# A change to a kernel

A Trainium2 kernel in raw Bass. Each change is traced through the code before it is run; then its result is given, and at the end why.

## The inputs

From the reference program:

~~~python
D_MODEL = 1024
BATCH = 1
SEQ = 256
DEPTH = 2
CHUNK = 64
Q_BLOCK = 128
HEAD_DIM = 64
N_HEADS_FOX = 6
N_HEADS_SB = 5
N_HEADS_DSA = 5
W_FOX = N_HEADS_FOX * HEAD_DIM
W_SB = N_HEADS_SB * HEAD_DIM
W_DSA = N_HEADS_DSA * HEAD_DIM
KV_LATENT = 128
N_IDX_HEADS = 4
IDX_DIM = 64
TOPK_MAX = 256
ROPE_THETA = 500000.0
ROPE_DIM = HEAD_DIM // 4
D_FF = 2816
N_BRANCH = 3
EPS = 1e-6
D_IN = 3 * W_FOX + N_HEADS_FOX + 3 * W_SB + W_DSA + KV_LATENT + N_IDX_HEADS * IDX_DIM + IDX_DIM + N_IDX_HEADS + N_BRANCH * D_MODEL
GRID_W = 64
CTX_LEN = 256
N_MOD = 9
NA_HEADS = 8
NA_HEAD_DIM = 64
NA_WIDTH = NA_HEADS * NA_HEAD_DIM
NA_KH = 8
NA_KW = 16
POOL_WINDOWS = (2, 4, 8, 16)
POOL_GROUPS = len(POOL_WINDOWS)
POOL_WIDTH = D_MODEL - NA_WIDTH
POOL_GROUP_DIM = POOL_WIDTH // POOL_GROUPS
EVEN_IN_WIDTH = 3 * NA_WIDTH + POOL_WIDTH
EVEN_MIX_WIDTH = NA_WIDTH + POOL_WIDTH
CONV_WIDTH = D_MODEL
CONV_K = 3
N_EVEN = (DEPTH + 1) // 2
N_ODD = DEPTH // 2
RMS_EPS = 1e-6
NEG_INF = -1e30
def setup_inputs(seed=0):
    out = dict(first_inputs(seed))
    for name, value in second_inputs(seed + 1).items():
        if name != "x":
            out[name + "_2"] = value
    return out
def setup_inputs(seed=0):
    import zlib
    import numpy as np
    out = dict(_drawn_inputs(seed))
    spreads = {}
    factors = {'g_kv_latent': 6.521,
     'g_idx_k': 2.759,
     'g_ffn2': 3.691,
     'mod_b_2': 3.161,
     'norm_g_2': 3.961,
     'na_rpb_2': 8.0,
     'final_g_2': 2.828}
    for name, (base, spread) in spreads.items():
        noise = np.random.default_rng([zlib.crc32(name.encode()), seed]).standard_normal(out[name].shape)
        drawn = base * np.exp(spread * noise) if base else spread * noise
        out[name] = jnp.asarray(drawn.astype(out[name].dtype))
    for name, factor in factors.items():
        out[name] = (out[name] * factor).astype(out[name].dtype)
    return out
~~~

## The kernel

This version passes the check below. Parts that the changes do not touch are left out, as marked.

~~~python
from contextlib import ExitStack
import concourse.bass as bass
import numpy as np
from concourse import mybir
ALU = mybir.AluOpType
ACT = mybir.ActivationFunctionType
F32 = mybir.dt.float32
F32R = mybir.dt.float32r
AX_X = mybir.AxisListType.X
P = 128
SEQ = 256
NB = SEQ // P
D = 1024
DC = D // P
# ... lines 15 to 24 left out
NEG = -1e30
UNIT = 2048
RING = 3
QA, KA, VA, FA = 0, 384, 768, 1152
QB, KB, VB = 1158, 1478, 1798
QC, CKV, QI, KI, WI, GATES = 2118, 2438, 2566, 2822, 2886, 2890
NPJ = GATES
NA_H = 8
NMOD = 9
# ... lines 34 to 41 stand in the diff
def constants():
    i = np.arange(P)
    parts = []
    def add(name, a):
        a = np.asarray(a, np.float32)
        full = np.zeros((P, a.shape[1]), np.float32)
        full[:a.shape[0]] = a
        at = sum(p.shape[1] for p in parts)
# ... lines 50 to 55 stand in the diff
    add("before", i[:, None] < i[None, :])
    add("after", i[:, None] > i[None, :])
    add("flip8", 8.0 * np.kron(np.eye(2), np.eye(64)[::-1]))
    k = np.arange(SEQ)
    for b in range(NB):
        q = b * P + i
        add(f"chunks{b}", np.where(k[None, :(b + 1) * P] // CHUNK > q[:, None] // CHUNK, NEG, 0.0))
    col = np.arange(64)
    start = np.clip(col - 8, 0, 64 - 16)
    ok = (col[None, :] >= start[:, None]) & (col[None, :] < start[:, None] + 16)
    add("window", np.tile(np.where(ok, 0.0, NEG), (2, 1)))
    pos = np.arange(SEQ, dtype=np.float32)
    inv = np.float32(500000.0) ** (-np.arange(0, 16, 2, dtype=np.float32) / np.float32(16))
    ang = (pos[:, None] * inv[None, :].astype(np.float32)).astype(np.float32)
    for name, f in (("cos", np.cos), ("sin", np.sin)):
        t = f(ang).astype(np.float32).reshape(NB, P, 8)
        add(name, t.transpose(1, 0, 2).reshape(P, NB * 8))
    return np.concatenate(parts, 1)
def pool_matrices():
    t = np.arange(SEQ)
    out = np.zeros((P, 4, NB, SEQ), np.float32)
    for g, w in enumerate((2, 4, 8, 16)):
        lo, hi = np.clip(t - w // 2, 0, SEQ), np.clip(t - w // 2 + w, 0, SEQ)
        s = np.arange(SEQ)
        a = ((s[:, None] >= lo[None]) & (s[:, None] < hi[None])) / (hi - lo)[None].astype(np.float64)
        a = (a - (s[:, None] == t[None])).astype(np.float32)
# ... lines 82 to 84 left out
def program(nc, t, out):
    with ExitStack() as ctx:
        made = {}
        def sem(name):
            if name not in made:
                made[name] = ctx.enter_context(nc.semaphore(name))
            return made[name]
        def sb(name, shape, dt=F32):
            return ctx.enter_context(nc.sbuf_tensor(name, shape, dt))
        ps = ctx.enter_context(nc.psum_tensor("ps", [P, 8, 512], F32))
# ... lines 95 to 97 left out
        X = sb("X", [P, NB, D])
        C = sb("C", [P, NB, D])
# ... lines 100 to 103 left out
        cst = sb("cst", [P, NCST])
        W0 = 5120
        arena = sb("arena", [P, W0 + 2 * NPJ + 6 * 1024])
        NV = P * len(t["vector_chunks"])
        vec = sb("vec", [P, NV])
        small = sb("small", [P, 512])
# ... lines 110 to 116 stand in the diff
            return cst[0:rows, at:at + n]
        ident, ones = cc("ident"), cc("ones").broadcast_to([P, P])
        xn = arena[:, 0:2048].rearrange("p (b d) -> p b d", b=NB)
        hf = arena[:, 2048:4096].rearrange("p (c t) -> p c t", c=DC)
        sg = arena[:, 4096:4608].rearrange("p (b f) -> p b f", b=NB)
        av = arena[:, 4608:5120].rearrange("p (b f) -> p b f", b=NB)
        PJ = arena[:, W0:W0 + 2 * NPJ].rearrange("p (b n) -> p b n", b=NB)
        GT = arena[:, W0 + 2 * NPJ:].rearrange("p (b n) -> p b n", b=NB)
        TT = arena[:, 0:20 * 256].rearrange("p (c t) -> p c t", c=20)
# ... lines 126 to 128 left out
        units = []
        pool_units = []
        def add_unit(*parts):
            units.append(parts)
            return len(units) - 1
        def kn1(w, row0, rows, n0, n):
            return w[row0:row0 + rows, n0:n0 + n]
        def kn(w, k0, nk, n0, n):
            return w[k0 * P:(k0 + nk) * P, n0:n0 + n].rearrange("(c p) n -> p c n", p=P)
        phases = []
        def phase(kind, **kw):
            phases.append(dict(kind=kind, **kw))
        x_writes = [0, 0]
        def ffn(w_gu, w_down, x, rstd=None, gate=None):
            u0 = len(units)
            units.extend([None] * (3 * GROUPS))
            phase("ffn", u0=u0, gu=w_gu, down=w_down, x=x, rstd=rstd, gate=gate,
                  f=sum(p["kind"] == "ffn" for p in phases))
            x_writes[x is C] += NB
        def norm(x, gain, shift=None):
            k = sum(p["kind"] == "norm" for p in phases)
            phase("norm", x=x, gain=gain, shift=shift, writes=x_writes[x is C], k=k)
            return rst[:, 2 * k:2 * k + 2] if shift is None else None
        def wide_group(w, n0, n, evac):
            us = []
            for k0 in (0, 4):
                u = add_unit((kn(w, k0, 4, n0, n), 0, 4, n, P))
                us.append((u, [(k0 + c, P, c * n) for c in range(4)]))
            return us, n, evac
        rst = small[:, 464:492]
        scrap = small[:, 492:493]
        eps = small[:, 493:494]
        unit_rms = [work[:, 3584 + b * P:3584 + (b + 1) * P] for b in range(NB)]
        def vcols(name, k):
            r = VEC_ROWS[name] + k
# ... lines 164 to 170 stand in the diff
                    if part == 0:
                        n0, n, ev = next(groups)
                    j, c = divmod(part, 4)
                    if c == 0:
                        u = add_unit((kn(w, 4 * j, 4, n0, n), 0, 4, n, P))
                        if n == 512:
                            pool_units.append(u)
                    out.append(("part", u, j, c, n, ev))
# ... lines 179 to 186 stand in the diff
        for l in range(DEPTH):
            rstd = norm(X, vcols("g_ffn1", l * DC))
            ffn(t["w_ffn1_gu"][l], t["w_ffn1_down"][l], X, rstd)
            rstd = norm(X, vcols("g_mix", l * DC))
            w = t["w_in"][l]
            def projected(n0, n1, *more):
                return wide_group(w, n0, n1 - n0, ("copy", [PJ[:, b, n0:n1] for b in range(NB)], *more))
            phase("dense", groups=[projected(*ends) for ends in PJ_FIRST], rstd=rstd, after_norm=True, conditions=l == 0, later=True)
# ... lines 195 to 202 stand in the diff
            phase("turn", src=[[PJ[:, b, at + c:at + min(c + P, n)] for b in range(NB)]
                               for at, n in ((QA, HF * HD), (QB, HS * HD), (QC, HX * HD)) for c in range(0, n, P)])
            gs = []
            for n0 in (0, 512):
                for r, (name, rows) in enumerate((("w_up_fox", HF * HD), ("w_up_sb", HS * HD), ("w_up_dsa", HX * HD))):
                    w = t[name][l]
                    full = rows // P
                    parts = [(kn(w, 0, full, n0, 512), 0, full, 512, P)]
                    ks = [(3 * r + c, P, c * 512) for c in range(full)]
                    if rows % P:
                        parts.append((kn1(w, full * P, rows % P, n0, 512), full * 512, 1, 512, rows % P))
                        ks.append((3 * r + full, rows % P, full * 512))
                    gs.append(([(add_unit(*parts), ks)], 512, ("merge", r, n0)))
            phase("dense", groups=gs)
            phase("turn", src=[[C[:, b, k * P:(k + 1) * P] for b in range(NB)] for k in range(DC)])
            c_read = len(phases)
            phase("dense", groups=[wide_group(t["w_out"][l], n0, 512, ("add", n0)) for n0 in (0, 512)])
# ... lines 220 to 222 left out
        phases[-1]["gains"] = [0]
        phase("final", second=False, x=X, writes=x_writes[0])
        x_writes[0] += NB
        def mcols(l, j, s):
            return modc[:, l, j * DC:(j + 1) * DC, s]
        for l in range(DEPTH):
            norm(X, mcols(l, 1, 0), mcols(l, 0, 0))
            ffn(t["ffn_w13_2"][l, 0], t["ffn_w2_2"][l, 0], X, gate=(2, l, 0))
            if l == 0:
                norm(C, mcols(l, 1, 1), mcols(l, 0, 1))
                ffn(t["ffn_w13_2"][l, 0], t["ffn_w2_2"][l, 0], C, gate=(2, l, 1))
            norm(X, mcols(l, 4, 0), mcols(l, 3, 0))
            if l == 0:
                w = t["even_w_in_2"][0]
                phase("dense", after_norm=True,
                      groups=[wide_group(w, n0, 512, ("copy", [PJ[:, b, n0:n0 + 512] for b in range(NB)]))
                              for n0 in range(0, 2048, 512)])
                norm(C, mcols(l, 4, 1), mcols(l, 3, 1))
                c_read = len(phases)
                phase("dense", after_norm=True,
# ... lines 243 to 249 stand in the diff
                                   for k in range(4)])
                wo = t["even_w_out_2"][0]
            else:
                w = t["conv_w_in_2"][0]
                phase("dense", after_norm=True,
                      groups=[wide_group(w, n0, 512, ("copy", [GT[:, b, n0:n0 + 512] for b in range(NB)]))
                              for n0 in range(0, 3072, 512)])
                phase("conv")
                wo = t["conv_w_out_2"][0]
            phase("dense", gate=(5, l, 0), groups=[wide_group(wo, n0, 512, ("addgate", n0)) for n0 in (0, 512)])
            x_writes[0] += NB
            norm(X, mcols(l, 7, 0), mcols(l, 6, 0))
            ffn(t["ffn_w13_2"][l, 1], t["ffn_w2_2"][l, 1], X, gate=(8, l, 0))
            if l == 0:
                phases[-1]["gains"] = [1]
        phase("final", second=True, x=X, writes=x_writes[0])
        NU = len(units)
# ... lines 267 to 273 stand in the diff
            if ph["kind"] == "beside":
                inside = ph
            if ph["kind"] == "beside_end":
                ph["pieces"] = inside["pieces"]
                u = inside["end"]
                continue
            if ph["kind"] == "ffn":
                u = ph["u0"] + 3 * GROUPS
            elif "groups" in ph:
                u = ph["groups"][-1][0][-1][0] + 1
        def close_phase(e, eng):
            eng.drain().then_inc(sem(f"phases_{e}"), 1)
        def open_phase(e, eng, n):
            if n and not phases[n]["kind"] in ("norm", "ffn", "final") and not phases[n].get("after_norm"):
# ... lines 288 to 290 left out
        def ahead(pace, kind):
            return pace[kind][0] if kind == "latent" else pace[kind]
# ... lines 293 to 298 left out
        def turned_copier(eng, take, copy, read, turned="heads_turned"):
            def copy_turned(src, odd, first=0):
                behind = 0
                for m in range(0, len(src), 2):
                    behind += 1
                    if odd is None or (m // 2) % 2 == odd:
                        take(turned, behind)
                        behind = 0
                        for j, blocks in enumerate(src[m:m + 2]):
                            rows = blocks[0].shape[-1]
                            i = copy(TT[0:rows, first + m + j, :], ps[0:rows, (m // 2) % 4, j * SEQ:(j + 1) * SEQ])
                        i.then_inc(sem(read), 1)
                if behind:
                    take(turned, behind)
            return copy_turned
        def linker(eng, name):
            n = [0]
            def link(i):
                n[0] += 1
                i.then_inc(sem(name), 1)
                eng.wait_ge(sem(name), n[0])
            return link
        def regions(u):
            return [(P, 0, UNIT)] if units[u] is None else [(rows, at, at + c * n) for _, at, c, n, rows in units[u]]
        def raw_count(u):
            return sum(2 if units[v] is None else len(units[v]) for v in range(u % RING, u + 1, RING))
        def reads_before(n):
            return sum(len(p["groups"]) for p in phases[:n]
                       if p["kind"] == "dense" and p["groups"][0][2][0] not in ("add", "addgate"))
# ... lines 328 to 335 left out
        def wait_lo(eng, u, lead=0):
            eng.wait_ge(s_lo, lead * RING + (u + 1))
            if u in pool_units:
                eng.wait_ge(s_lo_pool, pool_units.index(u) + 1)
# ... lines 340 to 353 left out
        class Beside:
# ... lines 355 to 358 left out
            def item(self, n):
# ... lines 360 to 365 left out
        def written(eng, ph, b):
            if ph["writes"]:
                eng.wait_ge(sem("c_written" if ph["x"] is C else "x_written"), ph["writes"] - NB + b + 1)
# ... lines 369 to 398 left out
        def softmax_items():
            items = []
            for h in range(HF):
                for b in range(NB):
                    n = (b + 1) * P
                    adds = [(ident, cc("causal"), b * P, P),
                            (ident[0:HF, h:h + 1].broadcast_to([HF, P]), csT[:, 0:n], 0, n)]
                    items.append(dict(q=TT[rows_of(h), h // 2, b * P:(b + 1) * P],
# ... lines 407 to 409 left out
            for h in range(HX):
                for b in range(NB):
                    n = (b + 1) * P
                    items.append(dict(q=TT[rows_of(h), 12 + h // 2, b * P:(b + 1) * P],
                                      k=[(TT[rows_of(h), 15, 0:n], 0, n)],
                                      adds=[(ident, score_add[:, b, 0:n], 0, n)], n=n,
# ... lines 416 to 418 left out
        def near_items():
            items = []
            for h in range(NA_H):
                for b in range(NB):
                    items.append(dict(q=TT[rows_of(h), h // 2, b * P:(b + 1) * P],
                                      k=[(TT[rows_of(h), 4 + h // 2, :], 0, SEQ), (TT[rows_of(h), 8 + h // 2, :], SEQ, SEQ)],
                                      adds=[(cc("flip8"), near_bias[2 * h + b], 0, SEQ), (ident, cc("window").unsqueeze(1).broadcast_to([P, 4, 64]), 0, SEQ)],
# ... lines 426 to 430 left out
        def rest_chunks():
            out = []
            for at, n in ((QA, 384), (KA, 384), (QB, 320), (KB, 320)):
                for c in range(0, n, P):
                    out.append([PJ[:, b, at + c:at + min(c + P, n)] for b in range(NB)])
            return out
        def index_chunks():
            out = [[PJ[:, b, QC + c:QC + min(c + P, HX * HD)] for b in range(NB)] for c in range(0, HX * HD, P)]
            dup = work[:, 0:512].rearrange("p (j b n) -> p j b n", j=2, b=NB)
            out.append([dup[:, 0, b, :] for b in range(NB)])
            out += [[PJ[:, b, QI + c:QI + c + P] for b in range(NB)] for c in (0, P)]
            out.append([dup[:, 1, b, :] for b in range(NB)])
# ... lines 443 to 449 left out
        sb_l1 = [work[:, SBW * (3 + j):SBW * (4 + j)] for j in range(2)]
        sb_ls = [work[:, SBW * (5 + j):SBW * (6 + j)] for j in range(2)]
        sb_a = [work[:, at:at + SBW] for at in (SBW * 7, 3584)]
        pool_out = [work[:, 512 + j * SEQ:512 + (j + 1) * SEQ] for j in range(2)]
        conv_in = [work[:, j * 512:j * 512 + SEQ + 2] for j in range(2)]
        conv_y = [work[:, 1024 + j * SEQ:1024 + (j + 1) * SEQ] for j in range(2)]
# ... lines 456 to 462 stand in the diff
        def _(sp):
            sp.dma_start(cst[:], t["consts"]).then_inc(sem("consts_in"), 16)
            sp.dma_start(X[:], t["x"][0].rearrange("(b p) d -> p b d", p=P)).then_inc(sem("x_in"), 16)
            for src, chunk, row in t["vectors"]:
                sp.dma_start(work[row:row + src.shape[0], chunk * P:(chunk + 1) * P], src).then_inc(sem("vectors_in"), 16)
            def free(u, lead=0):
                if u >= RING or not isinstance(lead, int):
                    wait_lo(sp, u - RING, lead)
            def load(u):
                free(u)
                for src, at, c, n, rows in units[u]:
                    dst = raw[0:rows, u % RING, at:at + c * n]
                    if c > 1:
                        dst = dst.rearrange("p (c n) -> p c n", c=c)
                    sp.dma_start(dst, src).then_inc(s_raw[u % RING], 16)
            begun = [0]
            def begin(u):
                while begun[0] <= u:
# ... lines 481 to 489 stand in the diff
                dst = raw[:, u % RING, :].rearrange("p (c s n) -> p c s n", c=4, s=2)
                for s in range(2):
                    sp.dma_start(dst[:, :, s, :], src[:, 4 * h:4 * h + 4, s, bass.ds(g0, GW)]).then_inc(s_raw[u % RING], 16)
            def load_down(ph, u, r0, lead=0):
                free(u, lead)
                for c in range(2):
                    sp.dma_start(raw[:, u % RING, c * D:(c + 1) * D],
                                 ph["down"][bass.ds(r0 + c * P, P), :]).then_inc(s_raw[u % RING], 16)
            for ph in phases:
                if ph["kind"] == "ffn":
# ... lines 500 to 507 left out
                    with sp.Fori(1, GROUPS - 1) as i:
# ... lines 509 to 511 left out
                elif "groups" in ph:
                    for us, _, _ in ph["groups"]:
                        for u, _ in us:
                            begin(u)
                elif ph["kind"] == "beside":
                    for o in ("pe", "act", "dve"):
                        if ph["after"]:
                            sp.wait_ge(sem(f"phases_{o}"), ph["after"])
                    begin(ph["first"] + 1)
                    for what, m, *p in ph["pieces"]:
# ... lines 522 to 527 stand in the diff
        @block.gpsimd
        def _(pool):
            def bcast(src):
                return src.partition_broadcast(P)
            def through(n):
                for o in ("pe", "act", "dve"):
                    pool.wait_ge(sem(f"phases_{o}"), n)
            for n, ph in enumerate(phases):
                if ph["kind"] == "beside_end":
                    for what, u, *p in ph["pieces"]:
# ... lines 538 to 542 left out
                elif ph["kind"] == "prepare":
# ... lines 544 to 549 left out
                elif ph["kind"] == "final":
                    through(n - 1)
                    pool.dma_start(gB, bcast(t["final_g_2" if ph["second"] else "g_final"])).then_inc(sem("g_in"), 16)
                    if not ph["second"]:
                        pool.dma_start(C[:], t["ctx_2"][0].rearrange("(b p) d -> p b d", p=P)).then_inc(sem("g_in"), 16)
                elif ph["kind"] == "near_turn":
                    through(n - 3)
                    rpb = t["na_rpb_2"]
                    for m in range(16):
                        h, b = m // 2, m % 2
                        for r in range(2):
                            rq = 2 * b + r
                            at = (h * 15 + 7 - rq) * 31 + 15 - 63
                            src = bass.AP(rpb.tensor, at, [[1, 64], [31, 4], [1, 64]])
                            pool.dma_start(near_bias[m][64 * r:64 * r + 64, :].rearrange("p (k c) -> p k c", k=4),
                                           src).then_inc(sem("near_in"), 16)
# ... lines 566 to 569 left out
        def _(pe):
            take = taker(pe)
            def mm(o, lhsT, rhs, first=True, last=True):
                return nc.tensor.matmul(o, lhsT, rhs, start=first, stop=last)
            def three(o, lh, ll, wh, wl, first, last):
                mm(o, lh, wh, first, False)
                mm(o, ll, wh, False, False)
                return mm(o, lh, wl, False, last)
            def turn(chunks, done, freed):
                for m, blocks in enumerate(chunks):
# ... lines 580 to 582 left out
                    for b, src in enumerate(blocks):
                        w = src.shape[-1]
                        i = nc.tensor.transpose(ps[0:w, bank, (m % 2) * SEQ + b * P:(m % 2) * SEQ + (b + 1) * P], src, ident)
# ... lines 586 to 595 left out
            def part(u, j, c, n, ev):
# ... lines 597 to 605 left out
                if c == 3:
                    i.then_inc(s_used, 1)
                    if j:
                        taken.append(1)
            def mod(m):
                total, turned = beside.banks
# ... lines 612 to 620 stand in the diff
                total, turned = beside.banks
# ... lines 622 to 628 stand in the diff
            def run_items(items, places=()):
                N = len(items)
                for n in range(N + 2):
                    if n < N:
                        it = items[n]
                        S = ps[:, n % 2, :]
                        for m, (k, at, w) in enumerate(it["k"]):
                            mine = [a for a in it["adds"] if at <= a[2] < at + w]
                            i = mm(S[:, at:at + w], it["q"], k, True, not mine)
# ... lines 638 to 640 left out
                    if 1 <= n <= N:
# ... lines 642 to 644 left out
                        for c in range(it["n"] // P):
                            i = nc.tensor.transpose(T[:, c * P:(c + 1) * P], prob[(n - 1) % 2][:, c * P:(c + 1) * P], ident)
                        i.then_inc(sem("item_turned"), 1)
                    if n >= 2:
# ... lines 649 to 652 left out
                        nk = it["n"] // P
                        for c in range(nk):
                            i = mm(it["y"], probT[n % 2][:, c * P:(c + 1) * P], it["v"][c], c == 0, c == nk - 1)
                        i.then_inc(sem("item_pv"), 1)
                    beside.item(n)
            def gate_rows(ph, half, bank):
                j, l, st = ph["gate"]
                for k in range(4):
                    i = mm(ps[:, bank, k * P:(k + 1) * P],
                           modc[:, l, j * DC + half * 4 + k, st:st + 1].broadcast_to([P, P]), ident)
                i.then_inc(sem("gate_turned"), 1)
            def dense(ph, nx, nb):
                gs = ph["groups"]
                waits = gs[0][2][0] not in ("add", "addgate")
                if ph.get("gate"):
                    for half in range(2):
                        gate_rows(ph, half, 4 + half)
                for g, (us, w, ev) in enumerate(gs):
# ... lines 671 to 673 left out
                    def part(u, ks, blocks):
                        wait_lo(pe, u)
                        r = u % RING
                        for kc, rows, at in ks:
                            first = u == us[0][0] and kc == ks[0][0]
                            last = u == us[-1][0] and kc == ks[-1][0]
                            for b in blocks:
                                i = three(ps[:, bank + b, 0:w], HThi[0:rows, kc, b * P:(b + 1) * P],
                                          HTlo[0:rows, kc, b * P:(b + 1) * P],
# ... lines 683 to 705 left out
                if waits and not ph.get("later"):
                    for _ in range(min(2, len(gs))):
                        take("group_read")
            def norm_turn(ph, b):
# ... lines 710 to 714 left out
                for half in range(2):
                    for k in range(4):
                        o = ps[:, 4 + 2 * b + half, k * P:(k + 1) * P]
                        src = ph["x"][:, b, (4 * half + k) * P:(4 * half + k + 1) * P]
                        i = nc.tensor.transpose(o, src, ident) if plain else mm(o, src, unit_rms[b])
                    i.then_inc(sem("h_turned" if plain or half else "h_scaled"), 1)
            def ffn(ph, nx, nb):
# ... lines 722 to 743 left out
                def down(u, b, c, own, first=False, last=False):
                    for h in range(2):
                        at = c * D + h * 512
                        i = three(ps[:, 4 + 2 * b + h, :], AT[own][0][:, c, b * P:(b + 1) * P], AT[own][1][:, c, b * P:(b + 1) * P],
                                  whi[:, u % RING, at:at + 512], wlo[:, u % RING, at:at + 512], first, last)
# ... lines 749 to 752 left out
                def step(lead, first):
# ... lines 754 to 757 left out
                    for c in range(2):
                        for b in range(NB):
                            i = down(u0 + 4, b, c, 0, first and c == 0)
# ... lines 761 to 791 left out
                if nx and nx["shift"] is None:
# ... lines 793 to 795 left out
                if ph["gate"]:
                    take("gate_read")
            pe.wait_ge(sem("consts_in"), 16)
            pe.wait_ge(sem("vectors_in"), 16 * len(t["vectors"]))
            for c, rows in enumerate(t["vector_chunks"]):
                i = nc.tensor.transpose(ps[:, c, 0:rows], work[0:rows, c * P:(c + 1) * P], ident[0:rows, 0:rows])
# ... lines 802 to 808 stand in the diff
                    take("vectors_copied")
                nb = phases[n - 1] if n and phases[n - 1]["kind"] == "norm" and phases[n - 1]["shift"] is not None else None
                if kind == "norm":
                    plain = ph["shift"] is None
                    for b in range(1 if follows(n - 1) and plain else 0, NB if plain else 1):
                        norm_turn(ph, b)
                elif kind == "turn":
                    turn(ph["src"], "turned", ("turned_read", "turned_read"))
# ... lines 817 to 826 left out
                elif kind == "prepare":
                    beside.go(beside.pace["prepare"])
                elif kind == "latent":
                    take("group_read", 2)
                    for b in range(NB):
                        i = nc.tensor.transpose(ps[:, 0, b * P:(b + 1) * P], PJ[:, b, CKV:CKV + P], ident)
                    i.then_inc(sem("latent_turned"), 1)
                    beside.go(beside.pace["latent"][1])
                    take("latent_copied")
                    for b in range(NB):
                        i = mm(ps[:, 1, b * P:(b + 1) * P], work[:, 512 + b * P:512 + (b + 1) * P], w_kv)
                    i.then_inc(sem("latent_up"), 1)
                elif kind == "turn_index":
                    turn(index_chunks(), "heads_turned", ("heads_read_dve", "heads_read_act"))
                elif kind == "index":
                    for b in range(NB):
                        n_k = (b + 1) * P
                        for h in range(HI):
                            i = mm(ps[:, 2 * b + h % 2, (h // 2) * SEQ:(h // 2) * SEQ + n_k],
                                   TT[rows_of(h), 16 + h // 2, b * P:(b + 1) * P], TT[rows_of(h), 18, 0:n_k])
                        i.then_inc(sem("index_dots"), 1)
                    beside.go(sum(beside.pace["index"]))
# ... lines 849 to 852 left out
                    mm(ps[:, 4, 0:HF], cc("upto"), fl2[:, 0, :])
                    mm(ps[:, 4, 8:8 + HF], ones, fl2[:, 0, :], True, False)
                    mm(ps[:, 4, 8:8 + HF], cc("upto"), fl2[:, 1, :], False, True).then_inc(sem("forget_summed"), 1)
                    take("forget_copied")
                    for b in range(NB):
                        i = nc.tensor.transpose(ps[0:HF, 4, b * P:(b + 1) * P], csum[:, b, :], ident)
                    i.then_inc(sem("forget_turned"), 1)
                elif kind == "softmax":
                    run_items(softmax_items(), [8, 16])
                elif kind == "near_turn":
                    turn(near_chunks(), "heads_turned", ("heads_read_dve", "heads_read_act"))
                    pe.wait_ge(sem("pool_in"), 32)
                    for n_g in range(5):
# ... lines 866 to 870 left out
                        if n_g >= 1:
# ... lines 872 to 875 left out
                            mm(ps[:, 6 + g % 2, 0:SEQ], poolW[:, g, :], work[:, (g % 2) * SEQ:(g % 2 + 1) * SEQ]).then_inc(sem("pool_mapped"), 1)
# ... lines 877 to 880 left out
                elif kind == "stick":
                    def z(h):
# ... lines 883 to 885 left out
                        mm(Z[:, SEQ:SBW], k[:, P:SEQ], q[:, P:SEQ]).then_inc(sem("stick_z"), 1)
                    def acc(h):
# ... lines 888 to 892 left out
                        mm(A[:, SEQ:SBW], cc("after"), l1[:, SEQ:SBW]).then_inc(sem("stick_acc"), 1)
                    def pv(h):
# ... lines 895 to 901 left out
                        mm(y[1], a[:, SEQ:SBW], v[1], False, True).then_inc(sem("stick_pv"), 1)
# ... lines 903 to 925 left out
        def _(act):
            take = taker(act)
            link = linker(act, "act_chain")
# ... lines 929 to 932 left out
            def hi_of_turned(dst, done, wait):
                for m in range(0, len(dst), 2):
                    bank = (m // 2) % 4
                    take(wait)
                    for j, (rows, o) in enumerate(dst[m:m + 2]):
                        i = A(o, ps[0:rows, bank, j * SEQ:(j + 1) * SEQ], ACT.Copy)
                    i.then_inc(sem(done), 1)
            def turn_dst(src, tile):
                return [(blocks[0].shape[-1], tile[0:blocks[0].shape[-1], m, :]) for m, blocks in enumerate(src)]
            def exps(items):
                for n, it in enumerate(items):
# ... lines 944 to 948 left out
                    beside.item(n)
                for n in (len(items), len(items) + 1):
                    beside.item(n)
# ... lines 952 to 964 left out
            beside = Beside(part, lambda m: None, lambda l, k0: None)
            def square(ph, b):
                written(act, ph, b)
                link(A(work[:, b * D:(b + 1) * D], ph["x"][:, b, :], ACT.Square, accum_out=ssq[:, b:b + 1]))
            def root(b):
                A(ssq2[:, b:b + 1], ssq[:, b:b + 1], ACT.Sqrt, scale=1.0 / D, bias=eps).then_inc(sem("root"), 1)
            def norm_block(ph, b):
                if ph["shift"] is not None:
                    square(ph, b)
                    root(b)
                for half in range(2):
                    if ph["shift"] is not None and half == 0:
                        take("h_scaled")
                        for k in range(4 * half, 4 * half + 4):
                            i = A(hf[:, k, b * P:(b + 1) * P], ps[:, 4 + 2 * b + half, (k % 4) * P:(k % 4 + 1) * P],
                                  ACT.Identity, scale=ph["gain"][:, k:k + 1], bias=ph["shift"][:, k:k + 1])
                        link(i)
                    else:
                        take("h_gained")
                    A(HThi[:, 4 * half:4 * half + 4, b * P:(b + 1) * P],
                      hf[:, 4 * half:4 * half + 4, b * P:(b + 1) * P], ACT.Copy).then_inc(sem("h_hi"), 1)
            def gate_copy(ph, half, bank, coef):
                take("gate_turned")
                A(gateB[:, half * 512:(half + 1) * 512], ps[:, bank, :], ACT.Copy, scale=coef).then_inc(sem("gate_read"), 1)
# ... lines 989 to 995 stand in the diff
                    for st, name in enumerate(("c", "c_ctx")):
                        r = VEC_ROWS[name]
                        A(CT[:, :, st:32:2], vec[:, r:r + DC].unsqueeze(2).broadcast_to([P, DC, 16]), ACT.Silu)
                if kind == "norm":
                    for b in range(1 if follows(n - 1) else 0, NB):
                        norm_block(ph, b)
                        split.upto(first_unit[n] + b + 1)
                    if ph["shift"] is None:
# ... lines 1004 to 1017 left out
                elif kind == "turn":
                    hi_of_turned(turn_dst(ph["src"], HThi), "turned_hi", "turned")
                elif kind == "ffn":
                    split.upto(first_unit[n] + RING)
                    u0, n0 = ph["u0"], ph["f"] * GROUPS
                    def silu(lead):
                        act.wait_ge(s_used, lead * RING + (u0 + 2) if isinstance(lead, int) and lead == 0
                                    else lead * RING + (u0 + 1))
                        for b in range(NB):
                            scale = 1.0 if ph["rstd"] is None else ph["rstd"][:, b:b + 1]
# ... lines 1028 to 1031 left out
                    def step(lead, first):
                        silu(0 if first else lead)
# ... lines 1034 to 1037 left out
                    if ph["rstd"] is not None:
# ... lines 1039 to 1144 left out
        def _(dve):
            take = taker(dve)
            link = linker(dve, "dve_chain")
            split = Splitter(dve, split_lo)
            V = nc.vector
            def lo_of_turned(src):
                for m in range(0, len(src), 2):
                    bank = (m // 2) % 4
                    take("turned_hi")
                    for j, blocks in enumerate(src[m:m + 2]):
                        rows = blocks[0].shape[-1]
# ... lines 1156 to 1160 left out
            def run_items(items, ys):
# ... lines 1162 to 1164 left out
                def sums(first, last, bank, outs):
                    dve.wait_ge(sem("item_pv"), base + last)
                    link(V.reciprocal(rinv[:, first:last], rsum[:, first:last]))
                    at = first
                    for o in outs:
                        n = 2 * o.shape[1]
                        r = rinv[:, at:at + n].rearrange("p (h b) -> p h b", b=NB).unsqueeze(3).broadcast_to([P, n // 2, NB, HD])
                        y = ps[:, bank, (at - first) * HD:(at - first + n) * HD].rearrange("p (h b d) -> p h b d", b=NB, d=HD)
# ... lines 1173 to 1176 left out
                for n in range(N + 2):
                    if n < N:
                        take("item_scores")
                        link(V.reduce_max(mx[:, n:n + 1], ps[:, n % 2, 0:items[n]["n"]], AX_X))
# ... lines 1181 to 1191 left out
                    beside.item(n)
            def rope(x, heads):
                c = cc("cos").rearrange("p (b n) -> p b n", b=NB)
                s = cc("sin").rearrange("p (b n) -> p b n", b=NB)
                for b in range(NB):
# ... lines 1197 to 1203 left out
                    link(V.tensor_tensor(tmp[3], x1, sn, ALU.mult))
                    V.tensor_tensor(x1, tmp[0], tmp[1], ALU.subtract)
                    link(V.tensor_tensor(x2, tmp[2], tmp[3], ALU.add))
            V.memset(eps, EPS)
            take("vectors_turned")
            for c, rows in enumerate(t["vector_chunks"]):
                i = V.tensor_copy(vec[:, c * P:c * P + rows], ps[:, c, 0:rows])
# ... lines 1211 to 1214 left out
                if c == 3:
                    split.upto(u + RING)
            def mod(m):
                dve.wait_ge(s_mod_used, m + 2)
                V.tensor_copy(mrow, ps[:, beside.banks[0], 0:MOD]).then_inc(sem("row_copied"), 1)
# ... lines 1220 to 1228 stand in the diff
                take("root")
                return V.reciprocal(rstd[:, b:b + 1], ssq2[:, b:b + 1])
            def norm_scale(ph, b):
                if ph["shift"] is not None:
                    rstd = rst[:, 2 * ph["k"]:2 * ph["k"] + 2]
                    link(inverse_root(rstd, b))
                    V.tensor_scalar(unit_rms[b], ident, rstd[:, b:b + 1], None, ALU.mult).then_inc(sem("rms_ready"), 1)
            def norm_parts(ph, b):
                if ph["shift"] is None:
                    for half in range(2):
                        take("h_turned")
                        V.tensor_tensor(hf[:, 4 * half:4 * half + 4, b * P:(b + 1) * P],
                                        ps[:, 4 + 2 * b + half, :].rearrange("p (k t) -> p k t", k=4),
                                        ph["gain"][:, 4 * half:4 * half + 4].unsqueeze(2).broadcast_to([P, 4, P]),
                                        ALU.mult).then_inc(sem("h_gained"), 1)
                else:
                    take("h_turned")
                    for k in range(4, 8):
                        i = V.tensor_scalar(hf[:, k, b * P:(b + 1) * P], ps[:, 5 + 2 * b, (k - 4) * P:(k - 3) * P],
                                            ph["gain"][:, k:k + 1], ph["shift"][:, k:k + 1], ALU.mult, ALU.add)
                    i.then_inc(sem("h_gained"), 1)
                for half in range(2):
                    take("h_hi")
                    at = (slice(None), slice(4 * half, 4 * half + 4), slice(b * P, (b + 1) * P))
                    V.tensor_tensor(HTlo[at], hf[at], HThi[at].bitcast(F32), ALU.subtract).then_inc(sem("h_ready"), 1)
            def norm_first(ph, b):
                if b == 0:
                    norm_scale(ph, 0)
                if b == (0 if ph["shift"] is None else 1):
                    norm_parts(ph, 0)
# ... lines 1259 to 1265 stand in the diff
                    for b in range(1 if follows(n - 1) else 0, NB):
                        norm_scale(ph, b)
                        norm_parts(ph, b)
                        split.upto(first_unit[n] + b + 1)
                    if ph["shift"] is None:
# ... lines 1271 to 1273 left out
                        link(i)
                        V.tensor_scalar(half_rstd, rstd, 0.5, None, ALU.mult).then_inc(sem("rstd_ready"), 1)
                    split.upto(first_unit[n] + RING)
                elif kind == "final":
                    take("g_in", 16 if ph["second"] else 32)
                    for b in range(NB):
                        take("root")
                        link(V.reciprocal(ssq2[:, b:b + 1], ssq2[:, b:b + 1]))
# ... lines 1282 to 1284 left out
                elif kind == "turn":
                    lo_of_turned(ph["src"])
                elif kind == "ffn":
                    split.upto(first_unit[n] + RING)
                    u0, n0 = ph["u0"], ph["f"] * GROUPS
                    if ph.get("gains"):
                        for l in ph["gains"]:
                            for s3 in range(3):
                                r = VEC_ROWS["norm_g"] + (l * 3 + s3) * DC
                                for st in range(2):
                                    m = modc[:, l, (3 * s3 + 1) * DC:(3 * s3 + 2) * DC, st]
                                    V.scalar_tensor_tensor(out=m, in0=m, scalar=1.0, in1=vec[:, r:r + DC], op0=ALU.add, op1=ALU.mult)
                    def times_up(lead):
                        for b in range(NB):
                            dve.wait_ge(sem("ffn_silu"), lead * 2 + (2 * n0 + b + 1))
                            if ph["rstd"] is None:
# ... lines 1301 to 1324 left out
                    for b in range(NB):
# ... lines 1326 to 1330 left out
                        if ph["gate"]:
                            link(V.tensor_tensor(xn[:, b, :], y, gateB, ALU.mult))
                            V.tensor_tensor(x[:, b, :], x[:, b, :], xn[:, b, :], ALU.add).then_inc(sem(name), 1)
                        else:
                            V.scalar_tensor_tensor(out=x[:, b, :], in0=y, scalar=0.5, in1=x[:, b, :],
                                                   op0=ALU.mult, op1=ALU.add).then_inc(sem(name), 1)
# ... lines 1337 to 1342 left out
                elif kind == "dense":
# ... lines 1344 to 1346 left out
                    for g, (us, w, ev) in enumerate(ph["groups"]):
# ... lines 1348 to 1353 left out
                        if ev[0] == "merge":
                            _, r, n0 = ev
# ... lines 1356 to 1411 left out
                elif kind == "index":
# ... lines 1413 to 1420 left out
                    def after(b):
                        dve.wait_ge(sem(f"index_step{b}"), count[b])
                    dve.wait_ge(sem("group_taken"), (len(PJ_LATER) + 3 * D // 512) * ph["l"] + 1)
                    V.tensor_tensor(fl[:], PJ[:, :, FA:FA + HF], bfr.unsqueeze(1).broadcast_to([P, NB, HF]),
                                    ALU.add).then_inc(sem("forget_sum"), 1)
# ... lines 1426 to 1480 left out
                elif kind == "stick":
                    before = cc("before")
                    def logs(h):
# ... lines 1484 to 1489 left out
                        V.tensor_tensor(l1[:, SEQ:SBW], l1[:, SEQ:SBW], before, ALU.mult).then_inc(sem("stick_l1"), 1)
                    def weight(h):
# ... lines 1492 to 1495 left out
                        V.tensor_tensor(a, ps[:, 2 + h % 2, 0:SBW], sb_ls[h % 2], ALU.add).then_inc(sem("stick_arg"), 1)
                        take("stick_exp")
                        V.tensor_tensor(a[:, 0:P], a[:, 0:P], before, ALU.mult)
                        V.tensor_tensor(a[:, SEQ:SBW], a[:, SEQ:SBW], before, ALU.mult).then_inc(sem("stick_a"), 1)
# ... lines 1500 to 1552 left out
        at, n = 0, ap.shape[0]
# ... lines 1554 to 1578 left out
~~~

## The check

Each version is built for the chip and then run in the instruction-level simulator with its race detector on. The run must end, and the outputs must be finite and agree with the reference within bounds. A version can fail by a data race, a semaphore race, a deadlock, NaN or inf, wrong values, a read of memory that it has not written, or a refusal by the build. The simulator fills memory that was never written with NaN and refuses most reads of bytes that still belong to an earlier tile. The race detector takes semaphore waits and drains, with what follows from them, as order. Queue order serves between TensorE's matmuls and transposes, except in the row-tile case below; on another engine it does not order a compute instruction's write after an earlier compute instruction's read, whatever the distance. It also counts as data races, when nothing orders them, two engines on one PSUM bank and 32-partition quadrant, reads included; two matmuls from different row tiles of one tiling mode into one bank and quadrant; and two Pool instructions in which different Q7 cores both read or both write the same 16 partitions, the cores being counted from each operand's start partition. A wait on an engine's compute instruction covers its earlier compute instructions. Most reads of SBUF or PSUM bytes last written under another tensor's name are refused, padding included.

## Change 1, to the kernel above

~~~diff
--- before.py
+++ after.py
@@ -34,8 +34,10 @@
 POOL_WORDS = 896
 PJ_FIRST = ((CKV, NPJ), (1926, CKV))
 PJ_LATER = ((902, 1414), (1414, 1926), (390, 902), (0, 390))
-BESIDE = ("mDDDDDDDDt" * 4 + "mDtDmDtDmDtDmDtD" * 5 + "mDtDmDDDtDDD",) * 2 + ("m" + "tm" * 19 + "t",)
-PACE = (dict(prepare=8, latent=(4, 2), turn_index=3, index=(4, 4, 4, 4, 4, 3), softmax=4, item=(2,), stick=6),) * 2 + (dict(item=(2, 2, 3)),)
+PROJECT = "DDDDDDDm" + "tDDm" + "DD" + "tDm" + "tDDDm" * 6 + "tDD"
+GATE = "mDtDD" + "mDtDmtD" * 8 + "D" * 21
+BESIDE = (PROJECT + GATE,) * 2 + ("m" + "tm" * 19 + "t",)
+PACE = (dict(prepare=8, latent=(4, 2), turn_index=3, index=(5, 5, 5, 5, 5, 8), softmax=5, item=(2, 3, 2), stick=3),) * 2 + (dict(near=1, item=(2,)),)
 MOD = 256
 SCALE = HD ** -0.5
 CONSTS = {}
@@ -50,6 +52,7 @@
         CONSTS[name] = (at, a.shape[1])
         parts.append(full)
     add("ident", np.eye(P))
+    add("pick", i[:, None] % 32 == np.arange(2)[None, :])
     add("upto", i[:, None] <= i[None, :])
     add("ones", np.ones((P, 1)))
     add("causal", np.where(i[None, :] > i[:, None], NEG, 0.0))
@@ -110,7 +113,8 @@
         work = sb("work", [P, 4096])
         modc = sb("modc", [P, DEPTH, NMOD * DC, 2])
         CT = sb("CT", [P, DC, 32])
-        mraw = C[:].rearrange("p b (c n) -> p b c n", c=4)
+        mraw = [C[:, b, :].rearrange("p (c n) -> p c n", c=4) for b in range(NB)]
+        mraw += [arena[:, at:at + 1024].rearrange("p (c n) -> p c n", c=4) for at in (3072, 4096)]
         mrow = work[:, 3072:3072 + MOD]
         def cc(name, rows=P):
             at, n = CONSTS[name]
@@ -164,7 +168,7 @@
             return vec[:, r:r + DC]
         mods = iter([(l, n0) for l in range(DEPTH) for n0 in range(0, NMOD * D, MOD)])
         mod_units = []
-        def pieces(order, w=None, groups=()):
+        def pieces(order, bufs, w=None, groups=()):
             out, part, groups = [], 0, iter(groups)
             for what in order:
                 if what == "D":
@@ -179,8 +183,10 @@
                     part = (part + 1) % 8
                 elif what == "m":
                     layer, column = next(mods)
-                    out.append(("mod", len(mod_units)))
-                    mod_units.extend(kn(t["mod_w_2"][layer], 4 * half, 4, column, MOD) for half in range(2))
+                    made = len(mod_units)
+                    out.append(("mod", made))
+                    mod_units.extend((kn(t["mod_w_2"][layer], 4 * half, 4, column, MOD), bufs[(made + half) % len(bufs)])
+                                     for half in range(2))
                 else:
                     out.append(("turn", layer, column // P))
             return out
@@ -195,8 +201,8 @@
             later = [(n0, n1 - n0, ("copy", [PJ[:, b, n0:n1] for b in range(NB)], rstd)) for n0, n1 in PJ_LATER]
             later += [(GATES + n0, 512, ("tanh", [GT[:, b, n0:n0 + 512] for b in range(NB)], rstd))
                       for n0 in range(0, 3 * D, 512)]
-            phase("beside", first=len(units), pieces=pieces(BESIDE[l], w, later), pace=PACE[l], end=len(units), banks=(5, 5),
-                  after=0 if l == 0 else c_read)
+            phase("beside", first=len(units), pieces=pieces(BESIDE[l], mraw[0:2], w, later), pace=PACE[l], end=len(units), banks=(5, 5),
+                  after=0 if l == 0 else c_read, late=0)
             for kind in ("prepare", "latent", "turn_index", "index", "softmax", "stick"):
                 phase(kind, l=l)
             phase("beside_end")
@@ -243,7 +249,7 @@
                       groups=[wide_group(w, n0, 512, ("copy", [GT[:, b, n0 - 512:n0] for b in range(NB)]))
                               for n0 in (512, 1024)])
                 phase("near_turn")
-                phase("beside", first=len(units), pieces=pieces(BESIDE[2]), pace=PACE[2], end=len(units), banks=(6, 7), after=c_read)
+                phase("beside", first=len(units), pieces=pieces(BESIDE[2], mraw), pace=PACE[2], end=len(units), banks=(6, 7), after=c_read, late=len(phases))
                 phase("near")
                 phase("beside_end")
                 phase("turn", src=[[work[:, 2048 + b * 512 + k * P:2048 + b * 512 + (k + 1) * P] for b in range(NB)]
@@ -267,7 +273,7 @@
         s_raw = [sem(f"raw_landed{r}") for r in range(RING)]
         s_hi, s_used = sem("unit_hi"), sem("unit_used")
         s_lo, s_lo_pool = sem("unit_lo"), sem("unit_lo_by_pool")
-        s_mod, s_mod_used = [sem(f"mod_landed{h}") for h in range(2)], sem("mod_used")
+        s_mod, s_mod_used = [sem(f"mod_landed{h}") for h in range(4)], sem("mod_used")
         first_unit, u = [], 0
         for n, ph in enumerate(phases):
             first_unit.append(u)
@@ -456,7 +462,6 @@
         conv_out = [work[:, 1536 + j * SEQ:1536 + (j + 1) * SEQ] for j in range(2)]
         gateB = GT.rearrange("p b n -> p (b n)")[:, 5120:6144]
         gB = GT.rearrange("p b n -> p (b n)")[:, 4096:5120]
-        four = small[:, 494:498].rearrange("p (k s) -> p k s", s=2)
         half_rstd = small[:, 498:500]
         block = ctx.enter_context(nc.Block())
         @block.sync
@@ -481,9 +486,10 @@
                     load(begun[0])
                     begun[0] += 1
             def load_mod(m):
-                if m >= 2:
-                    sp.wait_ge(s_mod_used, m - 1)
-                sp.dma_start(mraw[:, m % 2], mod_units[m]).then_inc(s_mod[m % 2], 16)
+                (src, buf), before = mod_units[m], [k for k in range(m) if mod_units[k][1] is mod_units[m][1]]
+                if before:
+                    sp.wait_ge(s_mod_used, before[-1] + 1)
+                sp.dma_start(buf, src).then_inc(s_mod[mraw.index(buf)], 16)
             def load_gu(ph, u, h, g0, lead=0):
                 free(u, lead)
                 src = ph["gu"].rearrange("(c p) (s n) -> p c s n", p=P, s=2)
@@ -522,6 +528,8 @@
                         if what == "part" and p[1] == 0:
                             begin(m + 2)
                         elif what == "mod":
+                            if mod_units[m][1] is mraw[2] and ph["late"]:
+                                sp.wait_ge(sem("phases_pe"), ph["late"])
                             load_mod(m)
                             load_mod(m + 1)
             sp.wait_ge(sem("out_written"), 16 * NB)
@@ -612,9 +620,10 @@
                 if total == turned:
                     settle(unread, "row_read")
                 for half in range(2):
-                    pe.wait_ge(s_mod[half], 16 * (m // 2 + 1))
+                    buf = mod_units[m + half][1]
+                    pe.wait_ge(s_mod[mraw.index(buf)], 16 * sum(o is buf for _, o in mod_units[:m + half + 1]))
                     for c in range(4):
-                        i = mm(ps[32 * c:32 * c + 32, total, 0:MOD], CT[:, 4 * half + c, :], mraw[:, half, c, :],
+                        i = mm(ps[32 * c:32 * c + 32, total, 0:MOD], CT[:, 4 * half + c, :], buf[:, c, :],
                                half == 0, half == 1)
                     i.then_inc(s_mod_used, 1)
             def turn_row(l, k0):
@@ -622,7 +631,7 @@
                 settle(unread, "row_read")
                 take("row_copied")
                 for k in range(MOD // P):
-                    i = nc.tensor.transpose(ps[:, turned, k * P:(k + 1) * P], mrow[:, k * P:(k + 1) * P], ident)
+                    i = mm(ps[:, turned, 2 * k:2 * k + 2], mrow[:, k * P:(k + 1) * P], cc("pick"))
                 i.then_inc(sem("row_turned"), 1)
                 unread.append(1)
             beside = Beside(part, mod, turn_row)
@@ -802,7 +811,7 @@
             i.then_inc(sem("vectors_turned"), 1)
             for n, ph in enumerate(phases):
                 kind = ph["kind"]
-                if kind in ("latent", "turn_index", "softmax"):
+                if kind in ("latent", "turn_index", "softmax", "near"):
                     beside.go(ahead(beside.pace, kind))
                 open_phase("pe", pe, n)
                 if n == 1:
@@ -989,7 +998,7 @@
             for n, ph in enumerate(phases):
                 kind = ph["kind"]
                 split.upto(first_unit[n] + RING - 1 if n else 0)
-                if kind in ("latent", "turn_index", "softmax"):
+                if kind in ("latent", "turn_index", "softmax", "near"):
                     beside.go(ahead(beside.pace, kind))
                 open_phase("act", act, n)
                 if ph.get("conditions"):
@@ -1220,9 +1229,7 @@
             def turn_row(l, k0):
                 take("row_turned")
                 r, nk = VEC_ROWS["mod_b"] + l * NMOD * DC + k0, MOD // P
-                rows = ps[:, beside.banks[1], 0:MOD].rearrange("p (k m r) -> p k r m", k=nk, m=4)
-                link(V.tensor_reduce(four, rows[:, :, 0:2, :], AX_X, ALU.add))
-                V.tensor_tensor(modc[:, l, k0:k0 + nk, :], four,
+                V.tensor_tensor(modc[:, l, k0:k0 + nk, :], ps[:, beside.banks[1], 0:2 * nk].rearrange("p (k s) -> p k s", s=2),
                                 vec[:, r:r + nk].unsqueeze(2).broadcast_to([P, nk, 2]), ALU.add).then_inc(sem("row_read"), 1)
             beside = Beside(part, mod, turn_row)
             def inverse_root(rstd, b):
@@ -1259,7 +1266,7 @@
             for n, ph in enumerate(phases):
                 kind = ph["kind"]
                 split.upto(first_unit[n] + RING - 1 if n else 0)
-                if kind in ("latent", "turn_index", "softmax"):
+                if kind in ("latent", "turn_index", "softmax", "near"):
                     beside.go(ahead(beside.pace, kind))
                 open_phase("dve", dve, n)
                 if kind == "norm":
~~~

### Trace

1. Hunks in order.
 - `BESIDE`/`PACE`: new order and pacing of parts (D), mods (m) and turns (t). The third dict gains `near=1`, and `item=(2,)` replaces `(2, 2, 3)`.
 - `constants`: adds `pick` [128,2].
 - `mraw`: becomes a list of four views, two in C and two at arena 3072 and 4096.
 - `pieces`: takes `bufs`; each mod unit carries its buffer.
 - beside phases: `mraw[0:2]` with `late=0`, or all four with `late=len(phases)`.
 - `s_mod`: four semaphores. `four` is removed.
 - `load_mod`, SP pieces loop, PE `mod`: waits per buffer.
 - PE `turn_row`: matmul with `pick` in place of two transposes. DVE `turn_row`: reads 4 columns, no reduce.
 - PE, ACT and DVE loops: `near` also calls `beside.go(ahead(...))` before `open_phase`.

2. Do the strings still cover all the work? PROJECT has D = 7+2+2+1+18+2 = 32, m = 1+1+1+6 = 9, t = 1+1+6+1 = 9. GATE has D = 3+24+21 = 48, m = 1+16 = 17, t = 17. The sum is 80 D, 26 m, 26 t. `later` has 4+6 = 10 groups of 8 parts, so 80. The mods are 26+26+20 = 72 = 2·36, matching the iterator. Each t follows its own m before the next m, so `layer, column` are the right ones.

3. Is projected data ready in time? Pieces through index: 8+(4+2)+3+(5·5+8) = 50, and PROJECT is 32+9+9 = 50 pieces, so its 32 D's, the four `PJ_LATER` groups, are all issued when `go(sum(beside.pace["index"]))` returns on PE. The forget gates at `FA` = 1152 lie in group (902,1414), whose eighth D is piece 9, inside the 17 pieces before index. The wait on `group_taken` can therefore be met. In softmax, 22 items plus 2 give 24 calls; if the tuple is cycled that is 8·7 = 56. 50+5+56 = 111, leaving 21 for stick and the end.

4. In the third beside there are 40 pieces: 1 from `near`, then 18 calls of 2, giving 37. Are pieces 37 to 39 (t, m, t) emitted? The old pace gave 42. The body of `Beside` and the `beside_end` branches of the engines are left out. A phase named `beside_end` exists on every engine's list, but whether it runs the rest cannot be read from the printed lines. This stays open.

5. Buffer choice, first beside: `made` = 0, so units 0 and 1 take buffers 0 and 1; 2 and 3 the same. The local `made` does not touch the dict in `program`. In `load_mod(2)`, `before` = [0], wait `s_mod_used >= 1`; PE increments once per half after its c = 3 matmul, and the Trainium skill (TensorE page) says matmuls complete in program order, so buffer 0 is read out. PE for m = 2, half 0: count of buffer 0 among the first three units is 2, wait 32. The next DMA on that semaphore starts only after PE has passed the earlier wait, so only one is in flight per semaphore.
 Third beside: made = 104, 104 % 4 = 0. Units 104 to 107 take buffers 0,1,2,3. Unit 104 has `before[-1]` = 102, wait 103, already reached. Unit 106 has none. Unit 108 waits 105. Last pair 142, 143: (142 % 4) = 2, `before[-1]` = 138, wait 139. PE wait on `s_mod[2]` at 142: ten uses, 160. These agree. `is` works since the slices keep the same objects; `index` on those objects finds the same place unless two different views compare equal, and their offsets differ.

6. Are arena 3072:5120 bytes free when unit 106 lands? They are `TT` chunks 12 to 19, the upper half of `hf`, `sg` and `av`. `near_items` reads TT chunks 0 to 3, 4 to 7 and 8 to 11, ending at 12·256 = 3072. SP waits `phases_pe >= late`, with late the index of the beside phase, so `near_turn` is closed on PE by `eng.drain().then_inc`. PE readers of `HThi/HTlo` follow `h_ready`, which DVE raises on the instruction reading `hf`, itself after ACT's `h_hi`. So old `hf` readers are ordered before the load. The place of the pool matrices is not shown; PE reads of them within `near_turn` would also be covered by this drain. `near_chunks` is left out, so no chunk above 11 is seen.

7. Can that SP wait hang? PE needs units 104 and 105 for its first mod only after `near_turn`. The beside's earlier waits are `after=c_read` and `begin(first+1)`, and the dense units before it were begun in earlier phases. PE reaches the close of `near_turn` without buffer 2. No cycle. In the first besides, SP's `begin(u+2)` waits for lo of u-1, an earlier unit; no wait there depends on a later mod load.
 After near, the following phases are turn and dense, whose `open_phase` comes before the next norm writes `hf`. PE has consumed every landed buffer by then.

8. Early `near` piece: PE writes bank 6 before `open_phase` of near. `near_turn` used bank 6 + g % 2 and another engine read it. The intervening `beside` index also passes through `open_phase("pe", pe, n)`, as its kind is not exempt. Its waiting lines are left out, but `close_phase` provides one semaphore per engine for it. DVE's early copy goes to `mrow`, work 3072:3328, outside the near outputs at work 2048:3072, and waits `s_mod_used >= m + 2`.

9. `mrow` has 128 partitions; partition 32c+j holds the partial sum of chunks c and 4+c for CT column j. CT columns alternate the two streams. `pick` column s is 1 where i % 32 == s, so the product [128 columns, 2] sums the four partial sums for stream s. The old reduce took r = 0,1 over m = 4: the same sum. Operands are fp32 in SBUF, K = 128, M = 128, N = 2, output in one bank. Does the second start destroy the first result? By the PSUM page of the Trainium skill a start clears bits over the bank, not data, so columns 0:2 survive while 2:4 are written.
 The constant is written by `consts_in`, which PE awaits. `cc("pick")` reads the table by name; the definition of `NCST` is left out. Growth is 8 bytes a partition, less than matters.

10. DVE side: 0:2·nk = 0:4 rearranged to [P,2,2] equals the shapes of `modc` slice and bias broadcast; only one tensor input is PSUM. The lost `link` guarded `four` only, and `four` has no other printed user. Banks (5,5): PE takes `row_copied` before overwriting bank 5, and the next `mod` settles `row_read`. In "mtD" the t directly after m still takes `row_copied`. `mrow` reuse is covered, since the next `s_mod_used` comes after the PE reads of `mrow`.

11. Weighing: counts, buffer semaphores, the pick sum and bank reuse close. The riskiest new access is the DMA into arena 3072:5120; it closes on `sp.wait_ge(sem("phases_pe"), ph["late"])`. What remains is step 4's three trailing pieces, in an unseen branch: were they dropped, `modc` would be read unwritten. No printed line shows that. The forecast is a pass.

Verdict before the run: it passes the check (chance of passing: 80 in 100).

### Result

The version passed the check.

## Why change 1 passed

A near version failed with a data race:

~~~text
RaceCondition: Single-core race (core 0)
WRITE(arena) without proper synchronization with prior op WRITE(arena) that updates pool_in to 16, but this WRITE only waited on pool_in >= 0. Both are SDMA packets (numbered per (queue, engine) ring, over the whole run, in the order their producers registered them): prior is packets on SWDGE queue 0 (qPoolDynamic) engines 0,1,2,3,4,5,6,7,8,9,10,11,12,13,14,15 (#42 on engine 0); current is packets on HWDGE queue of SP (qSPDynamicHW) engines 0,1,2,3,4,5,6,7,8,9,10,11,12,13,14,15 (#604 on engine 0): different DMA queues, and nothing but a waited semaphore orders packets across queues. Remedy: wa [cut]
[cut]
~~~

From that version to this one:

~~~diff
--- before.py
+++ after.py
@@ -184,6 +184,7 @@
                 elif what == "m":
                     layer, column = next(mods)
-                    out.append(("mod", len(mod_units)))
-                    mod_units.extend((kn(t["mod_w_2"][layer], 4 * half, 4, column, MOD), bufs[(len(mod_units) + half) % len(bufs)])
+                    made = len(mod_units)
+                    out.append(("mod", made))
+                    mod_units.extend((kn(t["mod_w_2"][layer], 4 * half, 4, column, MOD), bufs[(made + half) % len(bufs)])
                                      for half in range(2))
                 else:
~~~

The easiest place to break is the new DMA target at arena 3072:5120, written by SP for the third beside. SP tests only the first unit of each pair: `if mod_units[m][1] is mraw[2] and ph["late"]:`. The guard therefore needs `mraw[2]` always to be a pair's first buffer.

`made = len(mod_units)` ensures this. Units 104 to 107 take buffers 0, 1, 2, 3, so pair 104 stays in C and pair 106 waits `phases_pe >= late` before either arena buffer is touched. In `near_turn` PE runs `pe.wait_ge(sem("pool_in"), 32)`, so its closing count carries the order after the Pool queue's loads.

The near version evaluated `len(mod_units)` inside a generator that `extend` consumes while the list grows. This is Python's rule, visible in the code. For unit 105 the length is already 105, so the index is (105+1) % 4 = 2, the arena buffer. The guard at m = 104 sees buffer 0 and does not wait.

The message fits: an SP write to `arena` with only `pool_in >= 0` waited, against a Pool-queue write to `arena`. It does not name the unit; 105 is the likely one. The rule is in the message and in the Trainium skill's DMA page: DMAs on different queues are ordered only by a waited semaphore.

On a chip. No chip run of this version is shown, and a pass in the simulator leaves that open.

The trace in hindsight. The forecast was right. Step 5 decided it: "Units 104 to 107 take buffers 0,1,2,3", with step 6's wait on `phases_pe`. 

The cause was reached only partly. Step 5 does not say that this holds because `made` is fixed before the generator runs, nor that the guard looks at the first unit of a pair alone. Step 6 orders PE's reads of the pool matrices but leaves out the Pool queue's write of them, which `pe.wait_ge(sem("pool_in"), 32)` covers.

Step 4 left pieces 37 to 39 open on unprinted lines; the pass indicates they are issued. Steps 6 and 8 rested on the unprinted `near_chunks` and `open_phase` wait; the pass shows no fault there.

To carry over. When buffers are assigned by a list's length inside a generator passed to `extend` on that same list, recompute the length for each element. Then check that a guard testing only the first of a pair covers the second buffer too.
